# A change to a kernel

A Trainium2 kernel in raw Bass for eight cores. Each change is traced through the code before it is run; then its result is given, and at the end why.

## The reference

~~~python
import math
import jax, jax.numpy as jnp
from jax import lax
D_MODEL = 1024
BATCH = 4
SEQ = 4096
DEPTH = 1
N_META = 16
D_MIX = D_MODEL
D_CONV = D_MIX // 2
D_SSM = D_MIX - D_CONV
CONV_WIDTH = 31
SSM_GROUP = 16
N_SSM_GROUPS = D_SSM // SSM_GROUP
SSM_STATE = 64
N_DIR = 2
D_FF = 4 * D_MODEL
D_IN_PROJ = 2 * D_CONV + D_SSM
DT_MIN = 1e-3
DT_MAX = 1e-1
NORM_EPS = 1e-5
def _rms_norm(x, g):
    xf = x.astype(jnp.float32)
    y = xf * lax.rsqrt(jnp.mean(jnp.square(xf), axis=-1, keepdims=True) + NORM_EPS)
    return (y * g.astype(jnp.float32)).astype(x.dtype)
def _layer_norm(x, g, b):
    xf = x.astype(jnp.float32)
    xc = xf - jnp.mean(xf, axis=-1, keepdims=True)
    y = xc * lax.rsqrt(jnp.mean(jnp.square(xc), axis=-1, keepdims=True) + NORM_EPS)
    return (y * g.astype(jnp.float32) + b.astype(jnp.float32)).astype(x.dtype)
def _conv_module(v, gate, conv_w, conv_b, ln_g, ln_b):
    u = v * jax.nn.sigmoid(gate)
    pad = CONV_WIDTH // 2
    y = lax.conv_general_dilated(
        u, conv_w[:, None, :].astype(u.dtype), window_strides=(1,),
        padding=[(pad, pad)], dimension_numbers=('NWC', 'WIO', 'NWC'),
        feature_group_count=D_CONV)
    y = y + conv_b.astype(u.dtype)
    return jax.nn.silu(_layer_norm(y, ln_g, ln_b))
def _linear_recurrence_op(left, right):
    a_l, b_l = left
    a_r, b_r = right
    return a_r * a_l, a_r * b_l + b_r
def _s5_direction(u, lam_re, lam_im, log_dt, b_re, b_im, c_re, c_im, reverse):
    f32 = jnp.float32
    lam = lax.complex(lam_re.astype(f32), lam_im.astype(f32))
    dt = jnp.exp(log_dt.astype(f32))[:, None]
    lam_bar = jnp.exp(lam * dt)
    b_mat = lax.complex(b_re.astype(f32), b_im.astype(f32))
    b_bar = ((lam_bar - 1.0) / lam)[..., None] * b_mat
    c_mat = lax.complex(c_re.astype(f32), c_im.astype(f32))
    bu = jnp.einsum('gph,blgh->blgp', b_bar, u.astype(jnp.complex64))
    a = jnp.broadcast_to(lam_bar, bu.shape)
    _, states = lax.associative_scan(_linear_recurrence_op, (a, bu), reverse=reverse, axis=1)
    return jnp.einsum('ghp,blgp->blgh', c_mat, states).real
def _s5_mixer(u, lam_re, lam_im, log_dt, b_re, b_im, c_re, c_im, d_skip, glu_w, glu_b):
    bsz, length, _ = u.shape
    uf = u.astype(jnp.float32)
    ug = uf.reshape(bsz, length, N_SSM_GROUPS, SSM_GROUP)
    y = _s5_direction(ug, lam_re[0], lam_im[0], log_dt[0], b_re[0], b_im[0], c_re[0], c_im[0], False)
    for d in range(1, N_DIR):
        y = y + _s5_direction(ug, lam_re[d], lam_im[d], log_dt[d], b_re[d], b_im[d],
                              c_re[d], c_im[d], True)
    y = y.reshape(bsz, length, D_SSM) + d_skip.astype(jnp.float32) * uf
    y = jax.nn.gelu(y).astype(u.dtype)
    return y * jax.nn.sigmoid(y @ glu_w + glu_b)
def setup_inputs(seed: int = 0) -> dict:
    key = jax.random.key(seed)
    ks = jax.random.split(key, 24)
    f32 = jnp.float32
    def nrm(k, shape, scale):
        return jax.random.normal(k, shape, f32) * scale
    ssm_shape = (DEPTH, N_DIR, N_SSM_GROUPS, SSM_STATE)
    n_idx = jnp.arange(SSM_STATE, dtype=f32)
    return {
        'x': nrm(ks[0], (BATCH, SEQ, D_MODEL), 1.0),
        'meta_tokens': nrm(ks[1], (N_META, D_MODEL), 1.0),
        'norm_mix_g': 1.0 + nrm(ks[2], (DEPTH, D_MODEL), 0.01),
        'w_in': nrm(ks[3], (DEPTH, D_MODEL, D_IN_PROJ), D_MODEL ** -0.5),
        'conv_w': nrm(ks[4], (DEPTH, CONV_WIDTH, D_CONV), CONV_WIDTH ** -0.5),
        'conv_b': nrm(ks[5], (DEPTH, D_CONV), 0.01),
        'conv_ln_g': 1.0 + nrm(ks[6], (DEPTH, D_CONV), 0.01),
        'conv_ln_b': nrm(ks[7], (DEPTH, D_CONV), 0.01),
        'ssm_lam_re': -0.5 + nrm(ks[8], ssm_shape, 0.01),
        'ssm_lam_im': math.pi * n_idx + nrm(ks[9], ssm_shape, 0.01),
        'ssm_log_dt': jax.random.uniform(ks[10], (DEPTH, N_DIR, N_SSM_GROUPS), f32,
                                         math.log(DT_MIN), math.log(DT_MAX)),
        'ssm_b_re': nrm(ks[11], (DEPTH, N_DIR, N_SSM_GROUPS, SSM_STATE, SSM_GROUP), (2 * SSM_GROUP) ** -0.5),
        'ssm_b_im': nrm(ks[12], (DEPTH, N_DIR, N_SSM_GROUPS, SSM_STATE, SSM_GROUP), (2 * SSM_GROUP) ** -0.5),
        'ssm_c_re': nrm(ks[13], (DEPTH, N_DIR, N_SSM_GROUPS, SSM_GROUP, SSM_STATE), SSM_STATE ** -0.5),
        'ssm_c_im': nrm(ks[14], (DEPTH, N_DIR, N_SSM_GROUPS, SSM_GROUP, SSM_STATE), SSM_STATE ** -0.5),
        'ssm_d': nrm(ks[15], (DEPTH, D_SSM), 1.0),
        'ssm_glu_w': nrm(ks[16], (DEPTH, D_SSM, D_SSM), D_SSM ** -0.5),
        'ssm_glu_b': nrm(ks[17], (DEPTH, D_SSM), 0.01),
        'w_out': nrm(ks[18], (DEPTH, D_MIX, D_MODEL), D_MIX ** -0.5),
        'norm_ffn_g': 1.0 + nrm(ks[19], (DEPTH, D_MODEL), 0.01),
        'w_ff1': nrm(ks[20], (DEPTH, D_MODEL, D_FF), D_MODEL ** -0.5),
        'w_ff2': nrm(ks[21], (DEPTH, D_FF, D_MODEL), D_FF ** -0.5),
        'norm_final_g': 1.0 + nrm(ks[22], (D_MODEL,), 0.01),
    }
def reference(x, meta_tokens, norm_mix_g, w_in, conv_w, conv_b, conv_ln_g, conv_ln_b,
              ssm_lam_re, ssm_lam_im, ssm_log_dt, ssm_b_re, ssm_b_im, ssm_c_re, ssm_c_im,
              ssm_d, ssm_glu_w, ssm_glu_b, w_out, norm_ffn_g, w_ff1, w_ff2, norm_final_g):
    bsz = x.shape[0]
    meta = jnp.broadcast_to(meta_tokens[None].astype(x.dtype), (bsz, N_META, D_MODEL))
    h = jnp.concatenate([meta, x], axis=1)
    for layer in range(DEPTH):
        z = _rms_norm(h, norm_mix_g[layer])
        p = z @ w_in[layer]
        conv_v = p[..., :D_CONV]
        conv_gate = p[..., D_CONV:2 * D_CONV]
        ssm_u = p[..., 2 * D_CONV:]
        conv_out = _conv_module(conv_v, conv_gate, conv_w[layer], conv_b[layer],
                                conv_ln_g[layer], conv_ln_b[layer])
        ssm_out = _s5_mixer(ssm_u, ssm_lam_re[layer], ssm_lam_im[layer], ssm_log_dt[layer],
                            ssm_b_re[layer], ssm_b_im[layer], ssm_c_re[layer], ssm_c_im[layer],
                            ssm_d[layer], ssm_glu_w[layer], ssm_glu_b[layer])
        mixed = jnp.concatenate([conv_out, ssm_out.astype(conv_out.dtype)], axis=-1)
        h = h + mixed @ w_out[layer]
        z = _rms_norm(h, norm_ffn_g[layer])
        h = h + jnp.square(jax.nn.relu(z @ w_ff1[layer])) @ w_ff2[layer]
    h = _rms_norm(h, norm_final_g)
    return h[:, N_META:, :]
~~~

## The kernel

This version passes the check below. Parts that the changes do not touch are left out, as marked.

~~~python
import numpy as np
from contextlib import ExitStack
import concourse.bass as bass
import concourse.mybir as mybir
from concourse.bass_utils import run_bass_kernel_spmd
F32 = mybir.dt.float32
BF16 = mybir.dt.bfloat16
AF = mybir.ActivationFunctionType
ALU = mybir.AluOpType
class _Op:
    __slots__ = ("eng", "seq", "sigval", "dma", "sem", "target")
class Prog:
# ... lines 13 to 35 left out
    def place(self, key, group, off, size, p0=0, p1=128):
        self.where[key] = (group, off, off + size, p0, p1)
    def _touch(self, k):
# ... lines 39 to 42 left out
        g, a, b, p0, p1 = self.where[k]
        best = {}
        dmas = []
        for k2, (g2, a2, b2, q0, q1) in self.live.items():
            if g2 == g or a2 >= b or a >= b2 or q0 >= p1 or p0 >= q1:
                continue
            self.gone.add(k2)
# ... lines 50 to 103 left out
    def op(self, eng, fn, r=(), w=(), sig=True):
        deps = self._deps(r, w)
        o = _Op()
        o.eng = eng
        o.dma = False
        o.sem = None
        o.target = None
        for d in deps:
            self._wait_op(eng, d)
        ins = fn(self.eng[eng])
        self.eseq[eng] += 1
        o.seq = self.eseq[eng]
        if sig:
            self.ecnt[eng] += 1
            o.sigval = self.ecnt[eng]
            ins.then_inc(self.esem[eng], 1)
            self.esigs[eng].append((o.seq, o.sigval))
            if len(self.esigs[eng]) > 4096:
                del self.esigs[eng][:2048]
        else:
            o.sigval = None
        self._record(o, r, w)
        return o
# ... lines 127 to 153 left out
D = 1024
NOWN = 2048
LT = 4128
NU = 32
def _rows(dram, k0, s):
    return bass.AP(dram.tensor, (8 * k0 + s) * D, [[8 * D, 128], [1, D]])
def _build():
    nc = bass.Bass("TRN2", target_bir_lowering=False, dynamic_dma_scratch_size=4096)
    def din(name, shape):
        return nc.dram_tensor(name, list(shape), F32, kind="ExternalInput").ap()
    xl = din("xl", [LT, D])
    w_in_d = din("w_in", [D, 1536])
    w_out_d = din("w_out", [D, D])
    w_ff1_d = din("w_ff1", [D, 4096])
    w_ff2_d = din("w_ff2", [4096, D])
    glu_w_d = din("glu_w", [512, 512])
    pv_d = din("pv", [128, 20])
# ... lines 171 to 173 left out
    gfin_d = din("gfin", [D])
# ... lines 175 to 180 left out
    out_d = nc.dram_tensor("out", [NOWN, D], F32, kind="ExternalOutput").ap()
# ... lines 182 to 184 left out
    P = Prog(nc)
    rec = [None]
    def op(eng, fn, r=(), w=(), sig=True):
        if rec[0] is None:
            P.op(eng, fn, r, w, sig)
        else:
            rec[0].append((eng, fn, r, w, sig))
    def recorded(fn, *a):
        rec[0] = []
        out = fn(*a)
        got, rec[0] = rec[0], None
        return got, out
    pb = [P.ps("pb%d" % i, [128, 512], F32) for i in range(8)]
    pbk = ["pb%d" % i for i in range(8)]
    UF = 4224
    UO = UF + 16640
    CWO = UO + 16640
    WB2 = CWO + 34816
    WB1 = WB2 + 16384
    VV1 = WB1 + 16384
    VV2 = VV1 + 16384
    ZS = VV2 + 16384
    WIN = ZS + 33280
    SG = WIN + 24576
    UST = SG + 4096
# ... lines 210 to 222 left out
    def sb(name, shape, dt, off):
        t = at(name, shape, dt, off)
        P.place(name, name, off, size(shape, dt))
        return t
    ident = sm("ident", [128, 128], BF16)
    pv = sm("pv", [128, 20], F32)
# ... lines 229 to 241 left out
    pwre = sm("pwre", [128, 17, NU], F32)
    pwim = sm("pwim", [128, 17, NU], F32)
    pxre = sm("pxre", [128, 9, NU], F32)
    pximx = sm("pximx", [128, 9, NU, 2], F32)
    BBO = smp[0]
    bbar = sm("bbar", [128, NU, 2, 16], F32)
    bbf = sm("bbf", [128, NU * 32 + 16], BF16)
    CMO = smp[0]
    cmat = sm("cmat", [128, NU, 2, 16], F32)
    cx = sb("cx", [128, NU, 2, 16], F32, UST)
    assert smp[0] <= 225151, smp[0]
    lsa = sb("lsa", [128, 3, NU], F32, UF)
# ... lines 254 to 260 stand in the diff
    winu = at("winu", [128, 8, 512], BF16, WIN)
    winv = at("winv", [128, 8, 1024], BF16, WIN + 8192)
    for k in range(8):
        P.place("winu%d" % k, "win", WIN + 1024 * k, 1024)
        P.place("winv%d" % k, "win", WIN + 8192 + 2048 * k, 2048)
    wstu = at("wstu", [128, 8, 512], F32, VV1)
    for k in range(4):
        P.place("wstu%d" % k, "wstu", VV1 + 4096 * k, 4096)
    ust = [sb("ust%d" % i, [128, 512], BF16, UST + 1024 * i) for i in range(4)]
# ... lines 270 to 276 stand in the diff
        for q in range(4):
            key = "z%s%d_%d" % (kind, b, q)
            P.place(key, "z%s%d" % (kind, b), ZS + 8192 * slot_of(kind, b), 8192)
    def nr_of(n):
        return 32 if n == 0 else 128
    def load(n):
        kind, b, q = tiles[n]
        xt = XT[xbuf[n]]
        key = "xt%d" % xbuf[n]
        if kind == "sp":
            P.dma("sp", xt[0:16, :], xl[0:16, :], w=[key])
            P.dma("sp", xt[16:32, :], xl[2064:2080, :], w=[key])
        else:
            s, hf = 2 * b + q // 2, q % 2
            P.dma("sp", xt[:], _rows(xl, (260 if kind == "far" else 2) + 128 * hf, s), w=[key])
    def norm_bufs(n):
        return nr_of(n), XT[xbuf[n]], "xt%d" % xbuf[n], ZT[n % 2], "zt%d" % (n % 2), ss[n % 4], "ss%d" % (n % 4)
    def norm_sq(n):
        nr, xt, xk, z, zk, s4, sk = norm_bufs(n)
        op("act", lambda e: e.activation(z[:nr, :], xt[:nr, :], AF.Square, scale=1.0 / 32.0, accum_out=s4[:nr, 0:1]), r=[xk], w=[zk, sk])
    def norm_pow(n):
        nr, xt, xk, z, zk, s4, sk = norm_bufs(n)
        op("pool", lambda e: e.tensor_scalar(s4[:nr, 2:3], s4[:nr, 0:1], 1e-5, None, op0=ALU.add), r=[sk], w=[sk])
        op("pool", lambda e: e.tensor_tensor(s4[:nr, 1:2], s4[:nr, 2:3], mhalf[:nr, 0:1], op=ALU.pow), r=[sk, "mhalf"], w=[sk])
    def norm_z(n):
        nr, xt, xk, z, zk, s4, sk = norm_bufs(n)
        op("act", lambda e: e.activation(z[:nr, :], xt[:nr, :], AF.Identity, scale=s4[:nr, 1:2]), r=[xk, sk], w=[zk])
    def zdst(n):
        kind, b, q = tiles[n]
        if kind == "sp":
            return zsp[:], "zsp"
        return zsl[:, slot_of(kind, b), :, q * 128:(q + 1) * 128], "z%s%d_%d" % (kind, b, q)
# ... lines 309 to 311 left out
        bi = 4
# ... lines 313 to 322 left out
    def zkeys(kind, b):
        return ["zsp"] if kind == "sp" else ["z%s%d_%d" % (kind, b, q) for q in range(4)]
# ... lines 325 to 330 left out
    def tick():
        now[0] += 1
        for fn in due.pop(now[0], []):
            fn()
    def bounce_write(name, src, skey, b, c):
        P.dma("sp", bass.AP(scr[name], 512 * b + c * 128 * 2048, [[2048, 128], [1, 512]]), src, r=[skey], w=["scr_%s%d_%d" % (name, b, c)])
    def bounce_read(name, dst, group, b):
        for s in (2 * b, 2 * b + 1):
            P.dma("sp", dst[16 * s:16 * s + 16, :, :], bass.AP(scr[name], 256 * s, [[2048, 16], [16 * 2048, 32], [1, 256]]),
                  r=["scr_%s%d_%d" % (name, b, c) for c in range(4)], w=["%s_%d" % (group, s)])
# ... lines 341 to 352 left out
    uf = at("uf", [128, 32, 256], BF16, UF)
    uo = at("uo", [128, 32, 260], BF16, UO)
    for s in range(8):
        P.place("uf_%d" % s, "uf", UF, 16384, 16 * s, 16 * s + 16)
        P.place("uo_%d" % s, "uo", UO, 16640, 16 * s, 16 * s + 16)
    for h2 in range(2):
        P.place("uo_x%d" % h2, "uo", UO, 16640)
    ufk = ["uf_%d" % s for s in range(8)]
    uok = ["uo_%d" % s for s in range(8)] + ["uo_x0", "uo_x1"]
    ucnt = [0]
    def u_chunk(kind, b, c, ev):
# ... lines 364 to 367 left out
        bi = 0 if kind == "sp" else i
        for k in range(8):
            op("pe", lambda e, k=k: e.matmul(pb[bi][:, o0:o0 + n], winu[:, k, c * 128:(c + 1) * 128], zrhs(kind, b, k),
                                             start=(k == 0), stop=(k == 7)),
               r=["winu%d" % k] + zkeys(kind, b), w=[pbk[bi]], sig=(k == 7))
# ... lines 373 to 379 left out
        name = "uf" if kind == "far" else "uo"
# ... lines 381 to 386 left out
        if c == 3:
            after(2, lambda: bounce_read(name, uf if kind == "far" else uo[:, :, 2:258], name, b))
    tmpn = [0]
    def lt():
        tmpn[0] += 1
        return sb("lt%d" % tmpn[0], [128, NU], F32, UF + 384 + 128 * tmpn[0])[:], "lt%d" % tmpn[0]
    def tt(eng, o, a, b_, o_, r, w):
        op(eng, lambda e: e.tensor_tensor(o, a, b_, op=o_), r=r, w=w)
    def small(o, a, b_, o_):
        tt("dve", o[0], a[0], b_[0], o_, [a[1], b_[1]], [o[1]])
    def lam_setup():
        lre, lim, ldt = [(lsa[:, q, :], "lsa") for q in range(3)]
        dt, are, th, rr, s, c, t1, t2, t3, a, sre, sim_ = [lt() for _ in range(12)]
        l1 = ((pwre[:, 1, :], "pwre"), (pwim[:, 1, :], "pwim"))
# ... lines 401 to 406 left out
        act(s, th, AF.Sin, scale=1.0 / 32.0)
        act(c, th, AF.Sin, scale=1.0 / 32.0, bias=hpi[:, 0:1])
        for _ in range(5):
            small(t1, c, c, ALU.mult)
# ... lines 411 to 413 left out
            small(c, t1, t2, ALU.subtract)
        op("dve", lambda e: e.memset(pwre[:, 0, :], 1.0), w=["pwre"])
        op("dve", lambda e: e.memset(pwim[:, 0, :], 0.0), w=["pwim"])
        small(l1[0], rr, c, ALU.mult)
        small(l1[1], rr, s, ALU.mult)
        op("dve", lambda e: e.tensor_scalar(a[0], l1[0][0], -1.0, None, op0=ALU.add), r=["pwre"], w=[a[1]])
        small(t1, a, lre, ALU.mult)
        small(t2, l1[1], lim, ALU.mult)
        small(sre, t1, t2, ALU.add)
        small(t1, l1[1], lre, ALU.mult)
        small(t2, a, lim, ALU.mult)
        small(sim_, t1, t2, ALU.subtract)
        small(t1, lre, lre, ALU.mult)
        small(t2, lim, lim, ALU.mult)
        small(t3, t1, t2, ALU.add)
# ... lines 429 to 438 left out
        tt("pool", bbar[:, :, 0, :], bt1[:, :, 0, :], bt2[:, :, 0, :], ALU.subtract, ["bt1", "bt2"], ["bbar"])
        tt("pool", bbar[:, :, 1, :], bt1[:, :, 1, :], bt2[:, :, 1, :], ALU.add, ["bt1", "bt2"], ["bbar"])
        op("pool", lambda e: e.memset(bbf[:, NU * 32:], 0.0), w=["bbf"])
        op("pool", lambda e: e.tensor_copy(bbf[:, 0:NU * 32], bbar[:].rearrange("p u r h -> p (u r h)")), r=["bbar"], w=["bbf"])
        op("pool", lambda e: e.tensor_scalar(cmat[:, :, 1, :], cmat[:, :, 1, :], -1.0, None, op0=ALU.mult), r=["cmat"], w=["cmat"])
        n = 1
        while n < 16:
            cmul("dve", pwre, pwim, 1, n, n)
            n *= 2
    pt1 = sb("pt1", [128, 8, NU], F32, UF + 2048)
    pt2 = sb("pt2", [128, 8, NU], F32, UF + 3072)
    def cmul(eng, re, im, k0, n, kf, dst=None):
# ... lines 451 to 455 left out
        tt(eng, x1, a_re, f_re, ALU.mult, ["pwre"], ["pt1"])
        tt(eng, x2, a_im, f_im, ALU.mult, ["pwim"], ["pt2"])
        tt(eng, re[:, d0:d0 + n, :], x1, x2, ALU.subtract, ["pt1", "pt2"], ["pwre"])
        tt(eng, x1, a_re, f_im, ALU.mult, ["pwre", "pwim"], ["pt1"])
        tt(eng, x2, a_im, f_re, ALU.mult, ["pwre", "pwim"], ["pt2"])
        tt(eng, im[:, d0:d0 + n, :], x1, x2, ALU.add, ["pt1", "pt2"], ["pwim"])
    ptx = [sb("ptx%d" % i, [128, 8, NU], F32, UO + 12288 + 1024 * i) for i in range(2)]
    pq_re = sb("pq_re", [128, 9, NU], F32, UO + 8192)
    pq_im = sb("pq_im", [128, 9, NU], F32, UO + 9344)
    def px_setup():
        eng = "dve"
        def cm(d, n, a, f, last=False):
# ... lines 468 to 477 left out
            tt(eng, pq_im[:, d:d + n, :], yr, yi, ALU.add, ["ptx0", "ptx1"], ["pq_im"])
        op(eng, lambda e: e.tensor_copy(pq_re[:, 0, :], pwre[:, 16, :]), r=["pwre"], w=["pq_re"])
        op(eng, lambda e: e.tensor_copy(pq_im[:, 0, :], pwim[:, 16, :]), r=["pwim"], w=["pq_im"])
# ... lines 481 to 485 left out
        op(eng, lambda e: e.tensor_copy(pxre[:], pq_re[:]), r=["pq_re"], w=["pxre"])
        op(eng, lambda e: e.tensor_scalar(pximx[:, :, :, 0], pq_im[:], -1.0, None, op0=ALU.mult), r=["pq_im"], w=["pximx"])
        op(eng, lambda e: e.tensor_copy(pximx[:, :, :, 1], pq_im[:]), r=["pq_im"], w=["pximx"])
    wb = [at("wb%d" % d, [128, 2, 2, 16, 128], BF16, (WB2, WB1)[d]) for d in range(2)]
    for d in range(2):
        for m in range(2):
            for q in range(4):
                P.place("wb%d_%d_%d" % (d, m, q), "wb%d" % d, (WB2, WB1)[d], 16384)
    wt2 = [[sb("wt%d%d" % (k, r), [128, 8, 4, 16], F32, (UO, UF + 8704)[k] + 2048 * r) for r in range(2)] for k in range(2)]
    wsr = [[sb("wsr%d%d" % (k, i), [128, 4, 2, 8, 16], BF16, (UO, UF + 8704)[k] + 4096 + 2048 * (i if k == 0 else 0)) for i in range(2 - k)]
           for k in range(2)]
    wcnt = [0]
    pwb = [None]
    def wb_batch(d, m, q, st_):
        i = wcnt[0] % 2
# ... lines 501 to 524 stand in the diff
        return lambda: wb_rows(d, m, q, ws, wk)
    def wb_rows(d, m, q, ws, wk):
        bi = 6
        pbv = pb[bi][:].bitcast(BF16)
        for pp in range(4):
            for ri in range(2):
                j = pp * 2 + ri
                op("pe", lambda e, pp=pp, ri=ri, j=j: e.transpose(pbv[:, j * 128:(j + 1) * 128], ws[:, pp, ri].rearrange("p s h -> p (s h)"), ident[:]),
                   r=[wk, "ident"], w=[pbk[bi]], sig=(j == 7))
        src = pbv.rearrange("p (a r x) -> p a r x", a=4, r=2)
        dst = wb[d][:, m, :, 4 * q:4 * q + 4, :].rearrange("p r a x -> p a r x")
        op("act", lambda e: e.copy(dst, src), r=[pbk[bi]], w=["wb%d_%d_%d" % (d, m, q)])
# ... lines 537 to 544 stand in the diff
        shape = [128, 4, 17, 16]
        pre = pwre[:, ks, us].rearrange("p k u -> p u k").unsqueeze(3).to_broadcast(shape)
        pim = pwim[:, ks, us].rearrange("p k u -> p u k").unsqueeze(3).to_broadcast(shape)
        cc = [cmat[:, us, r, :].unsqueeze(2).to_broadcast(shape) for r in (ri, 1 - ri)]
        t1, t2 = ct[st_]
        k1, k2 = "cta%d" % st_, "ctb%d" % st_
        tt(eng, t1[:], pre, cc[0], ALU.mult, ["pwre", "cmat"], [k1])
        tt(eng, t2[:], pim, cc[1], ALU.mult, ["pwim", "cmat"], [k2])
        tt(eng, cw[:, us, ri], t1[:], t2[:], (ALU.add, ALU.subtract)[ri], [k1, k2], ["cw%d" % i])
    vf = at("vf", [128, 16, 2, 128], F32, VV1)
    vo = at("vo", [128, NU, 2, 128], F32, VV1)
    for i in range(8):
        P.place("vf%d" % i, "vf", VV1 + 2048 * i, 2048)
    for i in range(16):
        P.place("vo%d" % i, "vo", VV1 + 2048 * i, 2048)
    wbk = [["wb%d_%d_%d" % (d, m, q) for m in range(2) for q in range(4)] for d in range(2)]
    def v_pair(kind, i, bi, ev="act"):
        for x in range(2):
            d = 1 if kind == "far" else x
            pp = 2 * i + x if kind == "far" else i
            for ri in range(2):
                o0 = (x * 2 + ri) * 128
                for m in range(2):
                    for gi in range(2):
                        g = 2 * pp + gi
                        if kind == "far":
                            rhs = uf[:, g, m:m + 255:2]
                        elif d == 0:
                            rhs = uo[:, g, m:m + 255:2]
                        else:
                            rhs = uo[:, g, 4 + m:4 + m + 255:2]
                        first = x == 0 and ri == 0 and m == 0
                        last = x == 1 and ri == 1 and m == 1
# ... lines 578 to 584 stand in the diff
            dst = vf[:, 2 * i:2 * i + 2].rearrange("p u r (j b) -> p (u r) j b", j=8)
            op("act", lambda e: e.copy(dst, src.rearrange("p x (b j) -> p x j b", j=8)), r=[pbk[bi]], w=["vf%d" % i])
            return
        for x in range(2):
            dst = vo[:, 2 * i + x].rearrange("p r (j b) -> p r j b", j=8)
            s2 = src[:, 2 * x:2 * x + 2]
            s2 = (s2 if x == 0 else s2[:, :, ::-1]).rearrange("p x (b j) -> p x j b", j=8)
            if x == 0 or i % 4 == 3:
                op("act", lambda e, dst=dst, s2=s2: e.copy(dst, s2), r=[pbk[bi]], w=["vo%d" % i])
            else:
                op("dve", lambda e, dst=dst, s2=s2: e.tensor_copy(dst, s2), r=[pbk[bi]] + ["vo%d" % i], w=["vo%d" % i])
# ... lines 596 to 610 stand in the diff
        f_im = pi.unsqueeze(3).to_broadcast([128, nu, 2, nb])
        tt(eng, x1, src, f_re, ALU.mult, rk + [kr], [tk[0]])
        tt(eng, x2, swp, f_im, ALU.mult, rk + [ki], [tk[1]])
        tt(eng, dst[0], dst[1], x1, ALU.add, [tk[0]] + dst[2], dst[3])
        tt(eng, dst[0], dst[0], x2, ALU.add, [tk[1]] + dst[3], dst[3])
    def far_reduce(u0, nu, x1t, x2t, tk, eng="dve"):
        fk = ["vf%d" % i for i in range(u0 // 2, (u0 + nu) // 2)]
        V4 = vf[:, u0:u0 + nu].rearrange("p u r (j b) -> p u r b j", j=8)
        def step(src, swp, dst, jpow, nb):
            x1 = x1t[:, 0:nu * 2 * nb].rearrange("p (u r b) -> p u r b", u=nu, r=2)
            x2 = x2t[:, 0:nu * 2 * nb].rearrange("p (u r b) -> p u r b", u=nu, r=2)
            hstep(eng, x1, x2, (dst, dst, fk, fk), src, swp, jpow, nu, nb, fk, fk, tk, tab_far)
        out = []
        for j in range(6, -1, -1):
            out.append(lambda j=j: step(V4[:, :, :, :, j + 1], V4[:, :, ::-1, :, j + 1], V4[:, :, :, :, j], 0, 16))
        for bb in range(2, -1, -1):
            out.append(lambda bb=bb: step(V4[:, :, :, bb + 1::4, 0], V4[:, :, ::-1, bb + 1::4, 0], V4[:, :, :, bb::4, 0], 7, 4))
# ... lines 628 to 633 left out
    def ops_of(fn):
        return recorded(fn)[0]
# ... lines 636 to 640 left out
    class Scan:
        def __init__(self, eng, u0, u1, tmp, ck):
            self.eng, self.u0, self.u1, self.ck = eng, u0, u1, ck
            self.x1, self.x2, self.k1, self.k2 = tmp
# ... lines 645 to 647 left out
        def tab(self, j):
            if self.eng == "dve":
                return pxr_ps[:, j, self.u0:self.u1], pxi_ps[:, j, self.u0:self.u1], "pb5", "pb4"
            return pxre[:, j, self.u0:self.u1], pximx[:, j, self.u0:self.u1], "pxre", "pximx"
        def local(self):
            nu, vk = self.nu, self.vk
            x1, x2 = [t[:, 0:nu * 32].rearrange("p (u r b) -> p u r b", u=nu, r=2) for t in (self.x1, self.x2)]
            for j in range(1, 8):
                dst, src = self.X[:, :, :, j, :], self.X[:, :, :, j - 1, :]
                hstep(self.eng, x1, x2, (dst, dst, vk, vk), src, src[:, :, ::-1, :], 0, nu, 16, vk, vk, (self.k1, self.k2), self.tab)
        def carry(self):
# ... lines 659 to 663 left out
            for b in range(15):
                src, dst, xb = C[:, :, :, b], C[:, :, :, b + 1], self.X[:, :, :, 7, b]
                tt(eng, x1, src, pr.unsqueeze(2).to_broadcast([128, nu, 2]), ALU.mult, [ck, "cx", kr], [self.k1])
                tt(eng, x2, src[:, :, ::-1], pi, ALU.mult, [ck, "cx", ki], [self.k2])
                tt(eng, dst, xb, x1, ALU.add, self.vk + [self.k1], [ck])
                tt(eng, dst, dst, x2, ALU.add, [ck, self.k2], [ck])
        def corr(self, sk, u0, u1):
# ... lines 671 to 676 left out
            for j in range(8):
# ... lines 678 to 681 left out
                tt(eng, x1, C, f_re, ALU.mult, [ck, "cx", kr], [self.k1])
                tt(eng, x2, C[:, :, ::-1, :], f_im, ALU.mult, [ck, "cx", ki], [self.k2])
                tt(eng, dst, dst, x1, ALU.add, [self.k1] + vk, vk)
                tt(eng, S[:, 0::2, :, j, :], dst[:, 0::2], x2[:, 0::2], ALU.add, [self.k2] + vk, [sk])
                tt(eng, S[:, 1::2, :, 7 - j, ::-1], dst[:, 1::2], x2[:, 1::2], ALU.add, [self.k2] + vk, [sk])
    uc = at("uc", [128, 32, 260], BF16, UF)
    for s in range(8):
        P.place("uc_%d" % s, "uc", UF, 16640, 16 * s, 16 * s + 16)
    for h2 in range(2):
        P.place("uc_x%d" % h2, "uc", UF, 16640)
    uck = ["uc_%d" % s for s in range(8)] + ["uc_x0", "uc_x1"]
    usc = [sb("usc%d" % i, [128, 512], BF16, SG + 2048 + 1024 * i) for i in range(2)]
    sgt = sb("sgt", [128, 512], F32, SG)
    def vg_chunk(kind, b, c, banks, between=None):
        n = 32 if kind == "sp" else 512
        for half in range(2):
            bi = banks[half]
            for k in range(8):
                op("pe", lambda e, k=k, bi=bi, half=half: e.matmul(
                    pb[bi][:, 0:n], winv[:, k, (1 - half) * 512 + c * 128:(1 - half) * 512 + (c + 1) * 128], zrhs(kind, b, k),
                    start=(k == 0), stop=(k == 7)),
                   r=["winv%d" % k] + zkeys(kind, b), w=[pbk[bi]], sig=(k == 7))
        gb, vb = banks
        op("act", lambda e: e.activation(sgt[:, 0:n], pb[gb][:, 0:n], AF.Sigmoid), r=[pbk[gb]], w=["sgt"])
        if between is not None:
            between()
        if kind == "sp":
            src = pb[vb][:, 0:32].rearrange("p (k s) -> p k s", k=4)
            sg_ = sgt[:, 0:32].rearrange("p (k s) -> p k s", k=4)
            dst = stsp[:, :, c, :].rearrange("p s k -> p k s")
            op("dve", lambda e: e.tensor_tensor(dst, src, sg_, op=ALU.mult), r=[pbk[vb], "sgt"], w=["stsp"])
            return
        op("dve", lambda e: e.tensor_tensor(usc[c % 2][:], pb[vb][:], sgt[:], op=ALU.mult), r=[pbk[vb], "sgt"], w=["usc%d" % (c % 2)])
        after(1, lambda: bounce_write("uc", usc[c % 2][:], "usc%d" % (c % 2), b, c))
# ... lines 716 to 741 left out
    def strip_copy(i, bi):
# ... lines 743 to 746 left out
        tt("dve", dmsk[:, i, :], pb[bi][:, 240:256], dmsk[:, i, :], ALU.add, [pbk[bi], "dmsk", "rs%d" % i], ["dmsk"])
        tt("dve", dst[:, 240:256], pb[bi][:, 256:272], dmsk[:, i, :], ALU.add, [pbk[bi], "dmsk"], ["rs%d" % i])
    def strips_out():
        for j in range(4):
            for gi in range(2):
                P.dma("sp", bass.AP(srs, (2 * j + gi) * 16 * 496, [[496, 16], [8 * 16 * 496, 4], [1, 496]]),
                      rs[32 * j:32 * j + 16, gi::2, :], r=["rs%d" % i for i in range(gi, 8, 2)], w=["srs%d_%d" % (j, gi)])
    def kf_in():
        for s in range(8):
            P.dma("sp", kf[16 * s:16 * s + 16, :, :], bass.AP(srs, (7 - s) * 16, [[496, 16], [16 * 496, 32], [1, 384]]),
                  r=["srs%d_%d" % (j, gi) for j in range(4) for gi in range(2)], w=["kf_%d" % s])
    cwx = sb("cwx", [128, 32, 40], BF16, WB2 + 10240)
    cdb = [sb("cd%d" % i, [128, 4, 40, 16], BF16, WB2 + 5120 * i) for i in range(2)]
# ... lines 760 to 766 left out
    yv = at("yv", [128, 32, 256], F32, ZS)
    for i in range(16):
        P.place("yv%d" % i, "yv", ZS + 2048 * i, 2048)
    ysq = [sb("ysq%d" % i, [128, 2, 256], F32, (SG, CMO)[i // 2] + 2048 * (i % 2)) for i in range(4)]
    def conv_pair(i, bi):
# ... lines 772 to 779 left out
        for dg in range(2):
            g = 2 * i + dg
            op("act", lambda e, g=g, dg=dg: e.activation(yv[:, g, :], pb[bi][:, 256 * dg:256 * dg + 256], AF.Identity, bias=lnv[:, 0, g:g + 1]),
# ... lines 783 to 789 left out
    mean = sb("mean", [128, 256], F32, BBO)
    var = sb("var", [128, 256], F32, BBO + 1024)
    rstd = sb("rstd", [128, 256], F32, BBO + 2048)
    sil = at("sil", [128, 32, 256], BF16, UF)
    mixc = at("mixc", [128, 4, NOWN], BF16, WIN + 8192)
    mixs = at("mixs", [128, 4, NOWN], BF16, WB2)
    for c in range(4):
        P.place("sil%d" % c, "sil", UF + 4096 * c, 4096)
    def ln_stats(bm, bq):
        mp, rp = pb[4][:, 0:256], pb[5][:, 0:256]
        op("act", lambda e: e.copy(mean[:], pb[bm][:, 0:256]), r=[pbk[bm]], w=["mean"])
        tt("dve", mean[:], mean[:], pb[bm][:, 256:512], ALU.add, [pbk[bm], "mean"], ["mean"])
        tt("dve", var[:], mean[:], mean[:], ALU.mult, ["mean"], ["var"])
        tt("dve", var[:], pb[bq][:, 0:256], var[:], ALU.subtract, [pbk[bq], "var"], ["var"])
        tt("dve", var[:], var[:], pb[bq][:, 256:512], ALU.add, [pbk[bq], "var"], ["var"])
# ... lines 805 to 818 left out
    def ln_silu(i):
        yk = "yv%d" % i
        for dg in range(2):
            g = 2 * i + dg
            op("act", lambda e, g=g: e.activation(sil[:, g, :], yv[:, g, :], AF.Silu, bias=lnv[:, 2, g:g + 1], scale=lnv[:, 1, g:g + 1]),
# ... lines 824 to 832 left out
    for c in range(4):
        for gl in range(8):
            P.place("mixc%d_%d" % (c, gl), "mixc", WIN + 8192 + 4096 * c, 4096, 16 * gl, 16 * gl + 16)
            P.place("mixs%d_%d" % (c, gl), "mixs", WB2 + 4096 * c, 4096, 16 * gl, 16 * gl + 16)
    gs = at("gs", [128, 32, 256], BF16, VV1)
    for c in range(4):
        P.place("gs%d" % c, "gs", VV1 + 4096 * c, 4096)
    def ssm_out(pp0, banks, stk):
# ... lines 841 to 844 left out
        for gi in range(2):
            for dp in range(2):
# ... lines 847 to 850 left out
                mm(gi, full, kf[:, g, 128:256], uo[:, g, 2:258], kfk + uok, first=dp == 0)
                mm(gi, odd, kf[:, g, 256:384], uo[:, g, 2:258:2], kfk + uok)
                mm(gi, even, kf[:, g, 0:128], uo[:, g, 3:258:2], kfk + uok)
        for dp in range(2):
            pp = pp0 + dp
            n = 0
            for d in range(2):
                u = 2 * pp + d
# ... lines 859 to 871 left out
    gluw = sb("gluw", [128, 4, 512], BF16, UST)
    gsg = [sb("gsg%d" % i, [128, 512], F32, SG + 2048 * i) for i in range(2)]
    msk = [["mixs%d_%d" % (c, gl) for gl in range(8)] for c in range(4)]
    mck = [["mixc%d_%d" % (c, gl) for gl in range(8)] for c in range(4)]
# ... lines 876 to 881 left out
    def glu_post(b, banks):
        for m in range(4):
            i = m % 2
            op("act", lambda e, m=m, i=i: e.activation(gsg[i][:], pb[banks[m]][:], AF.Sigmoid, bias=pv[:, 16 + m:17 + m]),
               r=[pbk[banks[m]], "pv"], w=["gsg%d" % i])
            sl = mixs[:, m, b * 512:(b + 1) * 512]
            tt("dve", sl, sl, gsg[i][:], ALU.mult, ["gsg%d" % i, pbk[banks[3]]] + msk[m], ["mixg%d_%d" % (m, b)])
    wout = sb("wout", [128, 8, D], BF16, VV2)
    h = at("h", [128, 16, D], F32, UF)
    for i in range(16):
        P.place("h%d" % i, "h", UF + 4096 * i, 4096)
# ... lines 893 to 895 left out
    zt2 = [sb("zt2_%d" % i, [128, D], BF16, ZS + 24576 + 2048 * i) for i in range(2)]
    sq2 = sb("sq2", [128, D], BF16, ZS + 28672)
    w1c = [sb("w1c%d" % i, [128, 8, 512], BF16, (WIN, ZS + 8192)[i]) for i in range(2)]
    w2c = [sb("w2c%d" % i, [128, 4, D], BF16, ZS + 16384 * i) for i in range(2)]
# ... lines 900 to 904 left out
    def outproj(t):
        for half in range(2):
            pi_ = OPB[t % 3][half]
            for k in range(8):
                src = mixc if k < 4 else mixs
                keys = mck[k] if k < 4 else ["mixg%d_%d" % (k - 4, t // 4)]
# ... lines 911 to 914 left out
    def resid_add(t):
        for half in range(2):
            pi_ = OPB[t % 3][half]
            sl = h[:, t, half * 512:(half + 1) * 512]
            tt("dve", sl, sl, pb[pi_][:, :], ALU.add, ["h%d" % t, pbk[pi_]], ["h%d" % t])
    def rms(t, junk_ap, jk):
        s4, sk = ss[t % 4], "ss%d" % (t % 4)
        op("act", lambda e: e.activation(junk_ap, h[:, t, :], AF.Square, accum_out=s4[:, 0:1]), r=["h%d" % t], w=[jk, sk])
        op("act", lambda e: e.activation(s4[:, 1:2], s4[:, 0:1], AF.Sqrt, bias=epst[:, 0:1], scale=1.0 / D), r=[sk, "epst"], w=[sk])
        op("dve", lambda e: e.reciprocal(s4[:, 2:3], s4[:, 1:2]), r=[sk], w=[sk])
        return s4, sk
    def norm2(t):
        s4, sk = rms(t, sq2[:], "sq2")
        op("act", lambda e: e.activation(zt2[t % 2][:], h[:, t, :], AF.Identity, scale=s4[:, 2:3]), r=["h%d" % t, sk], w=["zt2_%d" % (t % 2)])
    def trans2(t):
        bi = 4 + t % 2
# ... lines 931 to 934 left out
        g3 = pv[:, 8:16].unsqueeze(2).to_broadcast([128, 8, 128])
        tt("dve", zf[:, :, t * 128:(t + 1) * 128], pbv.rearrange("p (k t) -> p k t", t=128), g3, ALU.mult, [pbk[bi], "pv"], ["zf%d" % t])
    hid = [sb("hid%d" % i, [128, 4, 512], BF16, (SG, UST)[i]) for i in range(2)]
    for i in range(2):
        for f in range(4):
            P.place("hid%d_%d" % (i, f), "hid%d" % i, (SG, UST)[i] + 1024 * f, 1024)
    rl = [sb("rl%d" % i, [128, 512], F32, PWO + 2048 * i) for i in range(2)]
    gfin = sb("gfin", [128, D], F32, CMO)
# ... lines 943 to 946 left out
    def ffn_hidden(step):
        fc, b = step // 4, step % 4
        hb = step % 2
        for f in range(4):
# ... lines 951 to 958 left out
            tt("pool", hid[hb][:, f, :], rl[rb][:], rl[rb][:], ALU.mult, ["rl%d" % rb], ["hid%d_%d" % (hb, f)])
    def ffn_out(step):
        fc, b = step // 4, step % 4
        hb = step % 2
        for ti in range(4):
            t = b * 4 + ti
            for half in range(2):
                pi_ = 4 + cnts["o"] % 4
                cnts["o"] += 1
                for f in range(4):
                    op("pe", lambda e, f=f, half=half: e.matmul(pb[pi_][:, :], hid[hb][:, f, ti * 128:(ti + 1) * 128],
                                                               w2c[fc % 2][:, f, half * 512:(half + 1) * 512],
                                                               start=(f == 0), stop=(f == 3)),
                       r=["w2c%d" % (fc % 2)] + ["hid%d_%d" % (hb, i) for i in range(4)], w=[pbk[pi_]], sig=(f == 3))
                sl = h[:, t, half * 512:(half + 1) * 512]
                tt("dve", sl, sl, pb[pi_][:, :], ALU.add, ["h%d" % t, pbk[pi_]], ["h%d" % t])
    def final_norm(t):
# ... lines 976 to 978 left out
        P.dma("sp", bass.AP(out_d.tensor, (8 * 128 * (t % 2) + t // 2) * D, [[8 * D, 128], [1, D]]), h[:, t, :], r=["h%d" % t],
              w=["out%d" % t], final=True)
    P.dma("act", lsa[:], lam_d, w=["lsa"])
    P.dma("act", pv[:], pv_d, w=["pv"])
    for n in range(4):
        load(n)
    P.dma("sp", braw[:], b_d, w=["braw"])
    for k in range(0, 8, 2):
        P.dma("sp", wstu[:, k:k + 2, :], w_in_v[:, k:k + 2, 1024:1536], w=["wstu%d" % (k // 2)])
# ... lines 988 to 999 left out
    def winv_scale(k):
        op("dve", lambda e: e.tensor_scalar(winv[:, k, :], wstv[k // 2 % 2][:, k % 2, :], pv[:, k:k + 1], None, op0=ALU.mult),
           r=["wstv%d" % (k // 2 % 2), "pv"], w=["winv%d" % k])
    def misc():
        op("dve", lambda e: e.tensor_copy(maskb[:], maskf[:]), r=["maskf"], w=["maskb"])
        for i in range(8):
            tt("dve", dmsk[:, i, :], maskf[:], dcol[:, i:i + 1].to_broadcast([128, 16]), ALU.mult, ["maskf", "dcol"], ["dmsk"])
    bg = []
    def push(fn, cost):
        got, _ = recorded(fn)
        for g in got:
            bg.append((cost if g[0] == "dve" else 0, g, None))
    def pump(budget):
        while bg and budget > 0:
            c, g, fin = bg.pop(0)
            budget -= c
            P.op(*g)
            if fin is not None:
# ... lines 1018 to 1024 stand in the diff
        if g[0] == "pool":
            cq.append(g)
        else:
            P.op(*g)
    for n in range(2):
# ... lines 1030 to 1043 stand in the diff
            if not cq and cw_list:
                cq.extend(recorded(cw_quad, *cw_list.pop(0), "pool", st_)[0])
            if cq:
                P.op(*cq.pop(0))
    def do_wb(st_):
        d, m, q = wb_list.pop(0)
        got, fin = recorded(wb_batch, d, m, q, st_)
        for g in got:
# ... lines 1052 to 1062 stand in the diff
        if n + 2 < NT:
            norm_sq(n + 2)
        while late:
            late.pop(0)()
# ... lines 1067 to 1072 stand in the diff
        if kind != "sp" and q == 3:
# ... lines 1074 to 1081 stand in the diff
            P.dma("sp", blk[:], blk_d, w=["blk"])
        if n < 17:
            if n in (4, 5, 9, 10):
                winv_load((4, 5, 9, 10).index(n))
            if n in (7, 8, 12, 13):
                for k in range(2):
# ... lines 1088 to 1132 stand in the diff
        cw_pump(2, 1)
        tick()
    tick()
    hst[-1]()
    special_put(uo, "uo")
    for c in range(4):
        vg_chunk("sp", 0, c, (1, 5) if c % 2 else (0, 4))
    special_bounce("c")
    for i, v in enumerate(range(16)):
        v_pair("own", v, (2, 3, 6, 7)[i % 4], "act" if i % 2 else "dve")
    pst1 = at("pst1", [128, 448], F32, WB2 + 12800)
    pst2 = at("pst2", [128, 448], F32, WB2 + 14592)
    P.place("pst1", "pst1", WB2 + 12800, 1792)
# ... lines 1146 to 1154 left out
    op("dve", lambda e: e.tensor_copy(pxi_ps, pximx[:, 0:8]), r=["pximx"], w=["pb4"])
    op("dve", lambda e: e.tensor_copy(pxr_ps, pxre[:, 0:8]), r=["pxre"], w=["pb5"])
    op("dve", lambda e: e.tensor_copy(mask_ps, maskf[:]), r=["maskf"], w=["pb5"])
    tmp = (pb[6], pb[7], "pb6", "pb7")
# ... lines 1159 to 1162 left out
    def vpump(n):
        for _ in range(n):
            if dq:
                P.op(*dq.pop(0))
    nb = 0
    while vq:
        vg_chunk(*vq.pop(0), ((0, 1), (2, 3))[nb % 2], lambda: vpump(10))
# ... lines 1170 to 1181 left out
    for i in range(16):
# ... lines 1183 to 1187 left out
        for _ in range(8):
            if corr:
                P.op(*corr.pop(0))
# ... lines 1191 to 1248 left out
def _core_inputs(inp, b, half):
# ... lines 1250 to 1252 left out
    z16 = np.zeros((16, D), f32)
# ... lines 1254 to 1264 left out
    pv = np.concatenate([col(inp["norm_mix_g"][0]), col(inp["norm_ffn_g"][0]), col(inp["ssm_glu_b"][0])], axis=1)
# ... lines 1266 to 1284 left out
    out = {
# ... lines 1286 to 1291 left out
        "pv": pv,
# ... lines 1293 to 1305 left out
def kernel(**inputs):
# ... lines 1307 to 1312 left out
    out = np.empty((4, 4096, D), np.float32)
# ... lines 1314 to 1320 left out
~~~

## The check

Each version is built for the chip and then run in the instruction-level simulator with its race detector on. The run must end, and the outputs must be finite and agree with the reference within bounds. A version can fail by a data race, a semaphore race, a deadlock, NaN or inf, wrong values, a read of memory that it has not written, or a refusal by the build. The simulator fills memory that was never written with NaN and refuses most reads of bytes that still belong to an earlier tile. The race detector takes semaphore waits and drains, with what follows from them, as order. Queue order serves between TensorE's matmuls and transposes, except in the row-tile case below; on another engine it does not order a compute instruction's write after an earlier compute instruction's read, whatever the distance. It also counts as data races, when nothing orders them, two engines on one PSUM bank and 32-partition quadrant, reads included; two matmuls from different row tiles of one tiling mode into one bank and quadrant; and two Pool instructions in which different Q7 cores both read or both write the same 16 partitions, the cores being counted from each operand's start partition. A wait on an engine's compute instruction covers its earlier compute instructions. Most reads of SBUF or PSUM bytes last written under another tensor's name are refused, padding included.

## Change 1, to the kernel above

~~~diff
--- before.py
+++ after.py
@@ -254,7 +254,7 @@
     braw = sb("braw", [128, NU, 2, 16], F32, UF + 4096)
     bt1 = sb("bt1", [128, NU, 2, 16], F32, UF + 8192)
     bt2 = sb("bt2", [128, NU, 2, 16], F32, UF + 12288)
-    XT = [sb("xt%d" % i, [128, D], F32, VV2 + 4096 * i if i < 3 else UO + 12288) for i in range(4)]
+    XT = [sb("xt%d" % i, [128, D], F32, VV2 + 4096 * i if i < 3 else SG) for i in range(4)]
     ZT = [sb("zt%d" % i, [128, D], BF16, VV2 + 12288 + 2048 * i) for i in range(2)]
     zsl = at("zsl", [128, 4, 8, 512], BF16, ZS)
     zsp = sb("zsp", [128, 8, 32], BF16, ZS + 32768)
@@ -270,7 +270,7 @@
     w_in_v = w_in_d.rearrange("(k p) n -> p k n", p=128)
     tiles = [("sp", 0, 0)] + [("far", b, q) for b in range(4) for q in range(4)] + \
             [("own", b, q) for b in range(4) for q in range(4)]
-    xbuf = [n % 4 if n < 17 else (n - 16) % 3 for n in range(33)]
+    xbuf = [n % 4 for n in range(33)]
     def slot_of(kind, b):
         return b % 2 if kind == "far" else (b + 2) % 4
     for kind, b in [("far", i) for i in range(4)] + [("own", i) for i in range(4)]:
@@ -501,24 +501,21 @@
         wcnt[0] += 1
         j = i if st_ == 0 else 0
         ws, wk = wsr[st_][j], "wsr%d%d" % (st_, j)
-        pwv = pb[7][:].rearrange("p (r k u) -> p r k u", r=2, k=16)
-        if pwb[0] != d:
-            pwb[0] = d
-            op("dve", lambda e: e.tensor_copy(pwv[:, 0], pwre[:, 0:16, d::2]), r=["pwre"], w=["pb7"])
-            op("dve", lambda e: e.tensor_copy(pwv[:, 1], pwim[:, 0:16, d::2]), r=["pwim"], w=["pb7"])
-        if d == 0:
-            k1 = 15 - 8 * m
-            ks = slice(k1, k1 - 8 if k1 >= 8 else None, -1)
-        else:
-            ks = slice(8 * m, 8 * m + 8)
+        pwv = pb[7][:, 0:256].rearrange("p (r k u) -> p r k u", r=2, k=8)
+        p0 = 8 * m if d == 1 else 8 * (1 - m)
+        if pwb[0] != (d, m):
+            pwb[0] = (d, m)
+            op("dve", lambda e: e.tensor_copy(pwv[:, 0], pwre[:, p0:p0 + 8, d::2]), r=["pwre"], w=["pb7a"])
+            op("dve", lambda e: e.tensor_copy(pwv[:, 1], pwim[:, p0:p0 + 8, d::2]), r=["pwim"], w=["pb7a"])
+        ks = slice(None, None, -1) if d == 0 else slice(0, 8)
         pre = pwv[:, 0, ks, 4 * q:4 * q + 4].unsqueeze(3).to_broadcast([128, 8, 4, 16])
         pim = pwv[:, 1, ks, 4 * q:4 * q + 4].unsqueeze(3).to_broadcast([128, 8, 4, 16])
         bb = [bbar[:, 8 * q + d:8 * q + d + 7:2, r, :].unsqueeze(1).to_broadcast([128, 8, 4, 16]) for r in range(2)]
         t1 = [pb[2 + r][:].rearrange("p (s a h) -> p s a h", s=8, a=4) for r in range(2)]
         for r in range(2):
-            tt("dve", t1[r], pre, bb[r], ALU.mult, ["pb7", "bbar"], [pbk[2 + r]])
+            tt("dve", t1[r], pre, bb[r], ALU.mult, ["pb7a", "bbar"], [pbk[2 + r]])
         for r in range(2):
-            tt("dve", wt2[st_][r][:], pim, bb[1 - r], ALU.mult, ["pb7", "bbar"], ["wt%d%d" % (st_, r)])
+            tt("dve", wt2[st_][r][:], pim, bb[1 - r], ALU.mult, ["pb7a", "bbar"], ["wt%d%d" % (st_, r)])
         for r in range(2):
             tt("dve", ws[:, :, r].rearrange("p a s h -> p s a h"), t1[r], wt2[st_][r][:], (ALU.subtract, ALU.add)[r],
                [pbk[2 + r], "wt%d%d" % (st_, r)], [wk])
@@ -537,8 +534,8 @@
     cw = at("cw", [128, NU, 2, 17, 16], BF16, CWO)
     for i in range(8):
         P.place("cw%d" % i, "cw", CWO + 8704 * (i % 4), 8704)
-    ct = [(sb("cta%d" % k, [128, 4, 17, 16], F32, (VV1, UF)[k]), sb("ctb%d" % k, [128, 4, 17, 16], F32, (VV1, UF)[k] + 4352))
-          for k in range(2)]
+    ct = [(sb("cta%d" % k, [128, 4, 17, 16], F32, (VV1, UF, ZS + 7680)[k]), sb("ctb%d" % k, [128, 4, 17, 16], F32, (VV1, UF, ZS + 7680)[k] + 4352))
+          for k in range(3)]
     def cw_quad(i, ri, eng, st_):
         d, us = i // 4, slice(8 * (i % 4) + i // 4, 8 * (i % 4) + i // 4 + 7, 2)
         ks = slice(0, 17) if d == 0 else slice(16, None, -1)
@@ -578,7 +575,7 @@
                         op("pe", lambda e, pp=pp, d=d, ri=ri, gi=gi, m=m, o0=o0, rhs=rhs, first=first, last=last: e.matmul(
                             pb[bi][64 * gi:64 * gi + 64, o0:o0 + 128], wb[d][:, m, ri, pp, 64 * gi:64 * gi + 64], rhs,
                             start=first, stop=last, skip_group_check=True, tile_position=(0, 64 * gi)),
-                           r=["wb%d_%d_%d" % (d, m, pp // 4)] + (ufk if kind == "far" else uok), w=[pbk[bi]],
+                           r=["wb%d_%d_%d" % (d, m, pp // 4)] + (ufk if kind == "far" else uok), w=[pbk[bi]] + (["pb7a", "pb7b"] if bi == 7 else []),
                            sig=last and gi == 1)
         src = pb[bi][:].rearrange("p (x k) -> p x k", x=4)
         if kind == "far":
@@ -596,15 +593,15 @@
     pxi_ps = pb[4][:].rearrange("p (j u r) -> p j u r", j=8, r=2)
     pxr_ps = pb[5][:, 0:256].rearrange("p (j u) -> p j u", j=8)
     mask_ps = pb[5][:, 256:272]
-    fr_ps = pb[7][:, 0:48].rearrange("p (j u) -> p j u", j=3)
-    fi_ps = pb[7][:, 48:144].rearrange("p (j u r) -> p j u r", j=3, r=2)
+    fr_ps = pb[7][:, 256:304].rearrange("p (j u) -> p j u", j=3)
+    fi_ps = pb[7][:, 304:400].rearrange("p (j u r) -> p j u r", j=3, r=2)
     def far_tab():
         for k, j in enumerate((0, 7, 8)):
-            op("dve", lambda e, k=k, j=j: e.tensor_copy(fr_ps[:, k], pxre[:, j, 1::2]), r=["pxre"], w=["pb7"])
-            op("dve", lambda e, k=k, j=j: e.tensor_copy(fi_ps[:, k], pximx[:, j, 1::2, :]), r=["pximx"], w=["pb7"])
+            op("dve", lambda e, k=k, j=j: e.tensor_copy(fr_ps[:, k], pxre[:, j, 1::2]), r=["pxre"], w=["pb7b"])
+            op("dve", lambda e, k=k, j=j: e.tensor_copy(fi_ps[:, k], pximx[:, j, 1::2, :]), r=["pximx"], w=["pb7b"])
     def tab_far(jpow):
         k = (0, 7, 8).index(jpow)
-        return fr_ps[:, k], fi_ps[:, k], "pb7", "pb7"
+        return fr_ps[:, k], fi_ps[:, k], "pb7b", "pb7b"
     def hstep(eng, x1, x2, dst, src, swp, jpow, nu, nb, rk, wk, tk, tab):
         pr, pi, kr, ki = tab(jpow)
         f_re = pr.unsqueeze(2).unsqueeze(3).to_broadcast([128, nu, 2, nb])
@@ -1018,7 +1015,7 @@
                 late.append(fin)
     def winu_scale():
         for k in range(8):
-            op("dve", lambda e, k=k: e.tensor_scalar(winu[:, k, :], wstu[:, k, :], pv[:, k:k + 1], None, op0=ALU.mult),
+            op("act", lambda e, k=k: e.activation(winu[:, k, :], wstu[:, k, :], AF.Identity, scale=pv[:, k:k + 1]),
                r=["wstu%d" % (k // 2), "pv"], w=["winu%d" % k])
     cq = []
     for g in recorded(lam_setup)[0]:
@@ -1030,14 +1027,14 @@
         norm_sq(n)
         norm_pow(n)
     norm_z(0)
-    push(winu_scale, 500)
+    wuq = recorded(winu_scale)[0]
     NT = len(tiles)
     loaded = set()
     late = []
     uq = []
     vq = []
     nv = 0
-    wb_list = [(1, m, q) for q in range(4) for m in range(2)] + [(0, m, q) for q in range(4) for m in range(2)]
+    wb_list = [(1, m, q) for m in range(2) for q in range(4)] + [(0, m, q) for m in (1, 0) for q in range(4)]
     cw_list = [(i, ri) for i in (4, 5, 6, 7, 0, 1, 2, 3) for ri in range(2)]
     def cw_pump(cnt, st_):
         for _ in range(cnt):
@@ -1052,11 +1049,8 @@
             bg.append((690, g, fin if g is got[-1] else None))
     for n in range(NT):
         kind, b, q = tiles[n]
-        ahead = [m for m in (n + 3, n + 4) if 4 <= m < NT and m not in loaded and (m < 17 or m <= n + 3)]
-        for m in ahead:
-            if m < 17 or m - 3 <= n:
-                loaded.add(m)
-                load(m)
+        if n + 4 < NT:
+            load(n + 4)
         trans(n, "act" if n % 2 or n < 7 else "dve")
         if n + 1 < NT:
             norm_z(n + 1)
@@ -1067,6 +1061,9 @@
         if uq:
             kd, ub, c = uq.pop(0)
             u_chunk(kd, ub, c, "act")
+        if n in (2, 3):
+            for g in wuq[4 * (n - 2):4 * (n - 2) + 4]:
+                P.op(*g)
         if n == 4:
             for c in range(4):
                 u_chunk("sp", 0, c, "act")
@@ -1074,8 +1071,8 @@
             uq += [(kind, b, c) for c in range(4)]
             if kind == "own":
                 vq += [(kind, b, c) for c in range(4)]
-        if n == 21:
-            push(px_setup, 180)
+        if n == 17:
+            push(px_setup, 350)
             push(misc, 100)
         if n == 12:
             P.dma("sp", lnv[:], lnv_d, w=["lnv"])
@@ -1088,45 +1085,48 @@
                     winv_scale(2 * (7, 8, 12, 13).index(n) + k)
             if n >= 5 and wb_list and len(bg) < 4 and (len(wb_list) > 8 or n > 13):
                 do_wb(0)
-            pump(3600 if n in (7, 8, 12, 13) else 4200)
+            pump(1500 if n in (7, 8, 12, 13) else 2900 if n % 2 == 0 else 3600)
             cw_pump(2 if n < 5 or n % 2 else 1, 0)
         else:
-            if 0 < n < 22:
-                cw_pump(2 if n < 21 else len(cq), 0)
-            if n < 25 and len(bg) < 4 and wb_list:
+            if n < 25:
+                if n in (20, 24):
+                    while cq:
+                        P.op(*cq.pop(0))
+                else:
+                    cw_pump(2 if n % 2 else 1, 0 if n < 20 else 2)
+            if n < 24 and len(bg) < 4 and wb_list:
                 do_wb(0)
             if 22 <= n < 26:
                 for _ in range(2):
                     v_pair("far", nv, 6)
                     nv += 1
                 if nv == 8:
-                    assert not wb_list
                     push(far_tab, 100)
                     hst = far_reduce(0, 16, pb[2], pb[3], ("pb2", "pb3"))
                     for f in hst[:-1]:
                         push(f, 650)
             if n >= 26:
-                cw_pump(2, 1)
-            if vq and n >= 22 and n % 2 == 0:
-                vg_chunk(*vq.pop(0), (1, 5))
+                cw_pump(2 if n % 2 else 1, 1)
             if n >= 26 and len(bg) < 4 and wb_list:
                 do_wb(1)
-            pump(4200)
+            pump(3600 if n < 26 else 4800)
         if n + 2 < NT:
             norm_pow(n + 2)
         tick()
     while uq:
         u_chunk(*uq.pop(0), "act")
+        if wb_list and len(bg) < 4:
+            do_wb(1)
         pump(2500)
-        cw_pump(2, 1)
+        cw_pump(1, 1)
         tick()
     nv = 0
-    while bg or late or wb_list or cw_list or cq or nv < 3:
+    while bg or late or wb_list or cw_list or cq or nv < 4:
         while late:
             late.pop(0)()
         if wb_list and len(bg) < 4:
             do_wb(1)
-        if vq and nv < 3:
+        if vq and nv < 4:
             vg_chunk(*vq.pop(0), (1, 5))
         nv += 1
         pump(3500)
~~~

### Trace

1. The diff by hunk.
- `XT[3]` moves from `UO + 12288` to `SG`, 4096 bytes; `xbuf` is `n % 4` for every tile.
- `wb_batch`: the power table shrinks to `pb[7][:, 0:256]`, key `pb7a`, refreshed per `(d, m)`.
- `ct` gains a third pair at `ZS + 7680`, 8704 bytes.
- `v_pair` writes `pb7a` and `pb7b` too when `bi == 7`.
- The far tables move to `pb[7][:, 256:400]`, key `pb7b`.
- `winu_scale` goes to ScalarE, issued at n = 2 and 3.
- `wb_list` is reordered by m.
- Loads become `load(n + 4)`. `px_setup` is pushed at n = 17. Pump budgets, `cw_pump` and `vg_chunk` placement change.
- The `while uq` loop gains `do_wb(1)`; the drain loop takes four `vg_chunk` calls.

2. Does XT[3] in `SG` meet `sgt` or `usc`? Both belong to `vg_chunk`. Its calls inside the n loop are removed; the first is now in the drain loop, after tile 31, the last user of xt3. No other early user of `SG` is printed. `load(n+4)` at n overwrites tile n's buffer. Both readers, `norm_sq(n)` (iteration n-2) and `norm_z(n)` (iteration n-1), are already recorded, so the load waits for them.

3. Power indices. For d = 0, m = 0 the old slice was 15..8; now p0 = 8, read reversed: 15..8. For m = 1, p0 = 0 gives 7..0. For d = 1, p0 = 8m is read forward. These agree. Size 2·8·16 = 256 columns, and the far tables occupy 256..399, so they are disjoint. Both are written and read by VectorE only; the first printed PE writer of bank 7 is the own `v_pair`, which names both new keys. The bank conflict is closed by `+ (["pb7a", "pb7b"] if bi == 7 else [])`.

4. Is `wstu` (VV1) still read after `cta0` and `ctb0` take VV1? At least five Pool operations of `lam_setup` are printed, all queued in `cq` ahead of any quad. Two pops per iteration give six by the end of n = 2, so at worst `cta0` (VV1 to VV1+4352) is touched then. It covers wstu0 and wstu1, whose readers k = 0..3 were issued earlier in n = 2. `ctb0` reaches wstu2 only at n = 3, after `wuq[4:8]`. Closed.

5. `ct[2]` covers ZS+7680..16384: the tail of slot 0 and all of slot 1. Far 3 is queued at n = 16 and its four `u_chunk` calls run at n = 17..20. `ct[2]` starts at n = 21, and `if n in (20, 24)` empties `cq` before slot 0 is rewritten by own 2 at n = 25. `ct[0]` ends at n = 20, before `vf` takes VV1 at n = 22. Closed.

6. Does stage-0 work leave `UO` before `uo` arrives? Own 0's `u_chunk` c = 3 runs at n = 24, and `after(2, ...)` fires at the tick ending n = 25. At 690 per operation, a batch has 6 operations, or 8 when `(d, m)` changes. Pumping: n = 5: 8 in, 6 out, 2 left; n = 6: 3 left; n = 7: 6; n = 8: 3; n = 9: 3; n = 10: 6; n = 11: 0; n = 12: 3; n = 13: 6; n = 14: 1; n = 15: 1; n = 16: the ninth batch enters, 4 left.

7. At n = 17 `px_setup` enters; some of its lines are left out. With about 35 operations at 350 it is finished at n = 20, `misc` at n = 21, and batches 10 and 11 run at n = 22 and 23. `n < 24` stops pushes with at most 3 + 8 operations pending; n = 23 and n = 24 pump six each, so all of them end by n = 24 and their `late` rows are issued at n = 25, before the tick. Closed. Batches 12 to 16 (sizes 6, 8, 6, 6, 6) remain for stage 1.

8. Stage 1 has a single staging tile. `wsr` is built with `for i in range(2 - k)`, so k = 1 has one entry, and `j = i if st_ == 0 else 0` always picks `wsr[1][0]`. Its reader, `wb_rows`, is not queued with the batch: `pump` only does `late.append(fin)`, and the transposes are issued when `late` is popped. Question: can a second stage-1 batch write `wsr[1][0]` before the first one's `late` is popped?

9. Where `late` is popped: once per trip of the n loop, and at the top of the drain loop. The `while uq` loop, printed whole in the diff, contains `u_chunk`, the new `do_wb(1)`, `pump(2500)`, `cw_pump`, `tick`. It has no pop of `late`.

10. How many trips? Own 3 is queued at n = 32, after that iteration's pop of own 2's last chunk, so there are four. `pump(2500)` issues four operations of 690 per trip (2070 after three, still positive budget).

11. State on entry. The far reduction is pushed at n = 25: six table copies, then four operations per step at 650. Ten steps are printed and a few lines are left out; index 8 in `tab_far` suggests about three more, so about 52 operations. Counts issued: 5 at n = 25, then 8 per trip at 4800: 13, 21, 29, 37, 45, and the rest at n = 31. At n = 32 batch 12 enters and all six operations run; its `fin` sits in `late`, since `late` was emptied earlier in that iteration.

12. Trip 1: `len(bg)` is 0, so batch 13 enters (8 operations) and its two copies and two `t1` products issue. Trip 2: four left, nothing pushed; the pump issues its `wt2` products and both writes of `ws`, that is `wsr[1][0]`. Batch 12's transposes have not been issued, so its data are lost. Trip 3: batch 14 enters and four issue. Trip 4: batch 15 enters; batch 14's two `ws` writes overwrite batch 13's.

13. The drain loop then pops `late` for batches 12, 13 and 14 together. All three `wb_rows` transpose the same tile, now holding batch 14, into `wb0_1_3`, `wb0_0_0` and `wb0_0_1`. Only the last is right.

14. Does this hang on the unseen step count? With 48 far operations batch 12 enters at n = 31 with one operation left over; it ends at n = 32, and trip 1 issues batch 13's two `ws` writes. With 64, batch 12 ends in trip 3 and batch 13's first `ws` write is issued in trip 4. With one batch fewer, batch 13 ends in trip 1 and batch 14 overwrites it in trip 2. Every count tried loses a batch.

15. Would dependency tracking object? The overwrite is DVE after DVE on the same key, and the later transposes wait on the last writer. All accesses are ordered, so no race arises; all bytes are written and finite, so neither NaN nor an unwritten read arises. Emission is linear with waits only on earlier operations, so this adds no hang.

16. Ranking. The remaining changes close. The certain fault is the stage-1 tile being refilled with `late` undrained: the forward input matrices of two blocks of groups hold another block's coefficients, which feed `v_pair("own", ...)` and the forward scan. The forecast is finite but wrong output.

Verdict before the run: it gives wrong values (chance of passing: 6 in 100).

### Result

The version gave wrong values.

~~~text
output 0 (4, 4096, 1024): relative error 2.744e-02 (under 2e-2 is asked for); farthest at (0, 2253, 770): -0.12883400917053223 for -0.3757143020629883
~~~

## Trying a fix

Steps 8 to 13 found it: in `while uq`, refilled `wsr10` loses forward input coefficients. This fits output 0's finite error, 2.744e-02 against 2e-2, farthest at (0, 2253, 770). The repair must issue pending `late` rows before each `pump`; popping there keeps the added `do_wb(1)`.

~~~diff
--- before.py
+++ after.py
@@ -1115,4 +1115,6 @@
         tick()
     while uq:
+        while late:
+            late.pop(0)()
         u_chunk(*uq.pop(0), "act")
         if wb_list and len(bg) < 4:
~~~

Every loop that pumps now drains `late` first. At most three operations of an old batch remain when another enters, and `pump(2500)` issues four, so two batches' `ws` writes cannot share a trip; 4800 issues seven, one short. Transposes only move earlier, ordered by `pb6` and `wsr10`; `wb0` is already live. No space is added and operation counts stand. The risk is a second numerical fault hidden behind this one in left-out lines. Chance of passing: 90 in 100.

The patched version passed the check.

The pass confirms that issuing pending rows at the top of each `while uq` trip is enough; the patched version was not run on a chip. The patch cures the fault and keeps `do_wb(1)`. It gives up only holding the transposes back. "The repair must issue pending `late` rows before each `pump`" is too strong: they are needed only before the next write of `wsr10`. The try's remark that 4800 is "one short" holds only when three operations are left over: with one or two left, seven operations reach a `ws` write of a new batch of six in the same pump, and the 3500 of the last loop, six operations, reaches one when one is left. With thirteen far steps neither case occurs, so the order is right for this schedule and not for every budget.

## Why change 1 failed

The rule comes from the code: `_deps` orders an operation only against accesses already recorded, so a reader still in `late` protects nothing. Before the change, `while uq` started no batch, and the removed `assert not wb_list` at n = 25 ensured that none was left for it. A chip would compute the same wrong blocks, because the program itself carries the wrong order (not run).

The trace in hindsight. The forecast was right; steps 8, 9 and 14 decided it. One count in step 11 is not settled by the printed code, and the forecast does not depend on it. Step 11 counts thirteen pushed steps; the code pushes only `hst[:-1]` and runs `hst[-1]()` after the loops, and twelve pushed steps would leave 48 operations in the queue, the first case that step 14 tries. Steps 12 and 13, and the two blocks of step 16, follow the count of 52. With 48, batch 13 overwrites batch 12 in trip 1, batch 14 overwrites it in trip 2 and batch 15 in trip 4, so three batches are lost. Which count holds is not settled by the printed code, since lines of `far_reduce` are left out. Step 7's figure of about 35 for `px_setup` is also a guess. The failing result and the pass after this order alone was repaired settle that a batch was lost, not which. Steps 2 to 7 are supported: the patched version keeps those changes.

To carry over. When deferred readers sit in a list and a new loop issues more writers of a single staging tile, check that this loop empties the list before each rewrite, because dependency tracking sees only operations already issued.
